# A change to a kernel

A Trainium2 kernel in raw Bass. Each change is traced through the code before it is run; then its result is given, and at the end why.

## The inputs

From the reference program:

~~~python
D_MODEL = 1024
BATCH = 1
SEQ = 256
DEPTH = 2
GRID_W = 64
CTX_LEN = 256
HEAD_DIM = 64
A_HEADS = 8
A_KV_HEADS = 2
A_GROUP = A_HEADS // A_KV_HEADS
B_HEADS = 4
C_GROUPS = 4
C_GROUP_DIM = 64
C_WIDTH = C_GROUPS * C_GROUP_DIM
POOL_WINDOWS = (2, 4, 8, 16)
NA_WIN_ROWS = 8
NA_WIN_COLS = 16
Q_BLOCK = 128
ROPE_THETA = 10000.0
AXIS_ROPE_DIM = HEAD_DIM // 2
N_BRANCHES = 3
D_FF = 2816
N_EXPERTS = 8
TOP_K = 2
D_FF_EXPERT = 3584
N_DENSE_LAYERS = (DEPTH + 1) // 2
N_MOE_LAYERS = DEPTH // 2
EPS = 1e-6
A_Q = A_HEADS * HEAD_DIM
A_KV = A_KV_HEADS * HEAD_DIM
B_W = B_HEADS * HEAD_DIM
IN_SPLITS = (A_Q, A_KV, A_KV, B_W, B_W, B_W, C_WIDTH, N_BRANCHES * D_MODEL)
IN_COLS = sum(IN_SPLITS)
kernel_name = "hybrid_parallel_gqa_natten_pool_moe_diffusion"
_drawn_inputs = setup_inputs
def setup_inputs(seed: int = 0) -> dict:
    key = jax.random.key(seed)
    ks = jax.random.split(key, 32)
    f32 = jnp.float32
    D = D_MODEL
    def nrm(k, shape, scale):
        return jax.random.normal(k, shape, f32) * scale
    return {
        "x": nrm(ks[0], (BATCH, SEQ, D), 1.0),
        "c": nrm(ks[1], (BATCH, D), 1.0),
        "ctx": nrm(ks[2], (BATCH, CTX_LEN, D), 1.0),
        "c_ctx": nrm(ks[3], (D,), 1.0),
        "w_mod": nrm(ks[4], (DEPTH, D, 6 * D), 0.5 * D ** -0.5),
        "b_mod": nrm(ks[5], (DEPTH, 6 * D), 0.02),
        "norm1_g": 1.0 + nrm(ks[6], (DEPTH, D), 0.02),
        "norm2_g": 1.0 + nrm(ks[7], (DEPTH, D), 0.02),
        "w_in": nrm(ks[8], (DEPTH, D, IN_COLS), D ** -0.5),
        "q_norm_g": 1.0 + nrm(ks[9], (DEPTH, HEAD_DIM), 0.02),
        "k_norm_g": 1.0 + nrm(ks[10], (DEPTH, HEAD_DIM), 0.02),
        "na_rel_bias": nrm(ks[11], (DEPTH, B_HEADS, 2 * NA_WIN_ROWS - 1, 2 * NA_WIN_COLS - 1), 0.5),
        "pool_w": nrm(ks[12], (DEPTH, C_GROUPS, C_GROUP_DIM, C_GROUP_DIM), C_GROUP_DIM ** -0.5),
        "pool_scale": 1.0 + nrm(ks[13], (DEPTH, C_WIDTH), 0.1),
        "w_branch_a": nrm(ks[14], (DEPTH, A_Q, D), A_Q ** -0.5),
        "w_branch_b": nrm(ks[15], (DEPTH, B_W, D), B_W ** -0.5),
        "w_branch_c": nrm(ks[16], (DEPTH, C_WIDTH, D), C_WIDTH ** -0.5),
        "w_out": nrm(ks[17], (DEPTH, D, D), D ** -0.5),
        "ffn_w1": nrm(ks[18], (N_DENSE_LAYERS, D, D_FF), D ** -0.5),
        "ffn_w3": nrm(ks[19], (N_DENSE_LAYERS, D, D_FF), D ** -0.5),
        "ffn_w2": nrm(ks[20], (N_DENSE_LAYERS, D_FF, D), D_FF ** -0.5),
        "router_w": nrm(ks[21], (N_MOE_LAYERS, D, N_EXPERTS), D ** -0.5),
        "router_b": nrm(ks[22], (N_MOE_LAYERS, N_EXPERTS), 0.01),
        "moe_w1": nrm(ks[23], (N_MOE_LAYERS, N_EXPERTS, D, D_FF_EXPERT), D ** -0.5),
        "moe_w3": nrm(ks[24], (N_MOE_LAYERS, N_EXPERTS, D, D_FF_EXPERT), D ** -0.5),
        "moe_w2": nrm(ks[25], (N_MOE_LAYERS, N_EXPERTS, D_FF_EXPERT, D), D_FF_EXPERT ** -0.5),
        "final_g": 1.0 + nrm(ks[26], (D,), 0.02),
    }
def setup_inputs(seed=0):
    import zlib
    import numpy as np
    out = dict(_drawn_inputs(seed))
    spreads = {}
    factors = {'norm1_g': 7.039,
     'norm2_g': 3.814,
     'q_norm_g': 8.0,
     'k_norm_g': 8.0,
     'na_rel_bias': 5.724,
     'router_b': 4.63,
     'final_g': 2.79}
    for name, (base, spread) in spreads.items():
        noise = np.random.default_rng([zlib.crc32(name.encode()), seed]).standard_normal(out[name].shape)
        drawn = base * np.exp(spread * noise) if base else spread * noise
        out[name] = __import__('jax').numpy.asarray(drawn.astype(out[name].dtype))
    for name, factor in factors.items():
        out[name] = (out[name] * factor).astype(out[name].dtype)
    return out
~~~

## The kernel

This version passes the check below. Parts that the changes do not touch are left out, as marked.

~~~python
from contextlib import ExitStack
import numpy as np
import concourse.bass as bass
from concourse import mybir
F32 = mybir.dt.float32
F32R = mybir.dt.float32r
I32 = mybir.dt.int32
ALU = mybir.AluOpType
ACT = mybir.ActivationFunctionType
AX = mybir.AxisListType.X
P = 128
D = 1024
DC = D // P
S = 256
T = 2 * S
CTX, LAT = 0, 1
DEPTH = 2
HD = 64
GRID_W = 64
# ... lines 20 to 23 left out
N_EXPERTS = 8
F_EXPERT = 3584
GROUPS = F_EXPERT // 256
SLOTS = 96
PASSES = -(-S // SLOTS)
# ... lines 29 to 35 stand in the diff
_at = 0
for _name, _n in (("ident", P), ("ones", P), ("perm", P), ("before", P), ("blk2", 2), ("cos", S), ("sin", S),
                  ("wmask", GRID_W), ("iota", PASSES * SLOTS), ("lower", 64), ("eps", 1)):
# ... lines 39 to 122 left out
def last_fill(slab):
    kind = slab[0]
    if kind == "mod":
        return slab
    if kind == "in":
        _, layer, s = slab
# ... lines 129 to 136 left out
    if kind in ("w1", "w3"):
        return slab + (1,)
    return ("down", slab[1], slab[2], 1)
EXPERT_SLABS = []
# ... lines 141 to 152 stand in the diff
        def at(name, kb, shape, dt=F32):
            return nc.alloc_sbuf_tensor_at(name, shape, dt, offset=base + -(-int(kb * 1024) // 32) * 32)
        def sem(name):
            return ctx.enter_context(nc.semaphore(name))
# ... lines 157 to 183 left out
        DT = at("DT", 164, [P, 2, T])
        H_NEW = at("H_NEW", 168, [P, 4, T])
# ... lines 186 to 192 stand in the diff
                        ("rms", 4), ("rrms", 4), ("qks", 40), ("qkr", 40), ("gq8", 1),
                        ("mx", 48), ("nm", 48), ("rs", 48), ("ri", 48), ("t1", S)):
            kb = -(-kb * 1024 // 32) * 32 / 1024
# ... lines 196 to 210 stand in the diff
        RANK, SEL, EX, W, POS, POS1, NSEL = (at(n, 149.5 + i / 8, [P, 2, 8]) for i, n in enumerate(
            ("RANK", "SEL", "EX", "W", "POS", "POS1", "NSEL")))
# ... lines 213 to 224 left out
        ident, ones, eps = const("ident"), const("ones"), const("eps")
        MOD = [small["mod0"], small["mod1"]]
        def mod_vec(layer, part, chunk, stream):
            col = (part * DC + chunk) * 2 + (1 - stream)
            return MOD[layer][:, col:col + 1]
        bank = [psum(f"bank{i}", [P, 512]) for i in range(BANKS)]
        turned = [psum(f"turned{i}", [P, 512]) for i in range(2)]
        pv_bank = psum("pv_bank", [P, 512])
# ... lines 233 to 240 left out
        cond_ready, cond_zeroed = sem("cond_ready"), sem("cond_zeroed")
# ... lines 242 to 265 left out
        ex_ready = sem("ex_ready")
        sel_ready, counts_ready = sem("sel_ready"), sem("counts_ready")
# ... lines 268 to 276 stand in the diff
        def acc(key):
            return bank[FILLS[key] % BANKS]
        def wait_full(eng, key):
            n = FILLS[key]
            eng.wait_ge(full[n % BANKS], n // BANKS + 1)
        def wait_taken(eng, key):
            n = FILLS[key]
            eng.wait_ge(free[n % BANKS], n // BANKS + 1)
        def freed(key):
            return free[FILLS[key] % BANKS]
        def slab_size(key):
            return PART_CHUNKS[key[1]] * 256 if key[0] == "w2" else SLAB
        def x_range(layer):
            return (0, T) if layer == 0 else (S, T)
        def streams_of(layer):
# ... lines 292 to 297 stand in the diff
            most = eng.value_load(MAXI[0:1, 0:1], min_val=0, max_val=S)
            with eng.If(most > SLOTS):
                with eng.Fori(0, N_EXPERTS) as e:
                    count = eng.value_load(COUNT[0:1, bass.ds(e, 1)], min_val=0, max_val=S)
                    for again in range(1, PASSES):
                        i = e * (PASSES - 1) + (N_EXPERTS + again - 1)
                        with eng.If(count > SLOTS * again):
                            body(e, i, again)
                            eng.wait_ge(x_added, i * 4 + 4)
                            eng.sem_inc(step_over, 1)
                        with eng.Else():
                            skip()
        block = ctx.enter_context(nc.Block())
        @block.sync
        def _(sp):
            def slab_source(key):
                kind = key[0]
# ... lines 315 to 322 left out
                _, part, i = key
# ... lines 324 to 326 left out
            def load_slab(n, key):
                if n >= RING:
                    before = order[n - RING]
                    if is_split(before):
                        sp.wait_ge(lo_ready, SPLITS[before] + 1)
                    else:
                        wait_full(sp, last_fill(before))
                dst = ring[n % RING].rearrange("p k n -> p (k n)")[:, 0:slab_size(key)]
                sp.dma_start(dst, slab_source(key)).then_inc(slab_in[n % RING], 16)
            order = list(SLABS)
            sp.dma_start(VEC[:], a["vecs"]).then_inc(vecs_in, 16)
            for n in range(2):
                load_slab(n, order[n])
            sp.dma_start(XT[:].rearrange("p k n -> p (k n)"), a["xt"]).then_inc(x_in, 16)
            sp.dma_start(CONST[:], a["consts"]).then_inc(consts_in, 16)
# ... lines 342 to 367 stand in the diff
                expert_head(e)
                expert_rest(e, i)
            overflow_steps(sp, overflow, lambda: [sp.sem_inc(s, 16 * ROUNDS) for s in moe_in])
            sp.wait_ge(out_ready, DC)
            sp.dma_start(a["out"], OUT[:].rearrange("p k n -> p (k n)")).then_inc(out_done, 16)
            sp.wait_ge(out_done, 16)
        @block.gpsimd
        def _(pool):
            pool.dma_start(POOL[:].rearrange("p a g n -> p (a g n)"), a["pool_mat"]).then_inc(pool_in, 16)
            lo_of = iter(SPLITS)
            def low_part():
# ... lines 379 to 385 left out
                nc.gpsimd.tensor_tensor(lo, raw, hi.bitcast(F32), ALU.subtract).then_inc(lo_ready, 1)
            def h_low_parts(key):
                for c in range(DC):
                    pool.wait_ge(h_hi_ready[key], c + 1)
                    nc.gpsimd.tensor_tensor(H_LO[:, c, :], H_NEW[:, c % 4, :], H_HI[:, c, :].bitcast(F32),
                                            ALU.subtract).then_inc(h_lo_ready[key], 1)
# ... lines 392 to 411 left out
            for part, n in enumerate(PART_CHUNKS):
                for s in range(n // 2):
                    low_part()
                    for m in range(2):
                        pool.wait_ge(hid_hi_ready, q + 1)
                        nc.gpsimd.tensor_tensor(HID_LO[:, 2 * s + m, :], HID[:, q % 4, :],
                                                HID_HI[:, 2 * s + m, :].bitcast(F32), ALU.subtract)\
                            .then_inc(hid_lo_ready, 1)
                        q += 1
                    low_part()
# ... lines 422 to 427 stand in the diff
                n = FILLS[key]
                if n >= BANKS:
                    pe.wait_ge(free[n % BANKS], n // BANKS)
                return bank[n % BANKS]
# ... lines 432 to 441 left out
            mm = nc.tensor.matmul
            def piece(parts, *at):
                return [t[at] for t in parts]
            def products(out, lhs, rhs, start, stop):
                if len(lhs) == 1:
                    return mm(out, lhs[0], rhs[0], start=start, stop=stop)
                mm(out, lhs[0], rhs[0], start=start, stop=False)
                mm(out, lhs[0], rhs[1], start=False, stop=False)
                return mm(out, lhs[1], rhs[0], start=False, stop=stop)
# ... lines 451 to 457 left out
            def chain(out, pairs):
                last = len(pairs) - 1
                for k, (lhs, rhs) in enumerate(pairs):
                    ins = mm(out, lhs, rhs, start=k == 0, stop=k == last)
                return ins
# ... lines 463 to 541 left out
            def qk_norm(layer):
                tq = 4 if layer == 0 else 2
                out = fill(("qkstat", layer))
                for j in range(5):
                    pe.wait_ge(qk_sq[layer], j + 1)
                    for t in range(tq if j < 4 else 4):
                        col = 2 * (j * tq + t)
# ... lines 549 to 553 left out
                for j in range(5):
# ... lines 555 to 557 left out
                    for t in range(tq if j < 4 else 4):
                        col = 2 * (j * tq + t)
# ... lines 560 to 575 left out
            def attention(layer):
                units = attention_units(layer)
                c_lat = lat_col(layer)
                def scores(u):
                    branch, h, stream = units[u]
                    q, p0, k, _, _ = place(branch, h)
                    col = c_lat if stream == LAT else 0
# ... lines 583 to 612 left out
                def values(u):
                    branch, h, stream = units[u]
                    _, p0, _, vcol, _ = place(branch, h)
# ... lines 616 to 691 left out
            def feed_forward():
                later = list(MOD_IN_FFN)
                done = 0
                for part, n in enumerate(PART_CHUNKS):
# ... lines 696 to 710 left out
                    pe.wait_ge(hid_lo_ready, done)
# ... lines 712 to 722 left out
            def route():
# ... lines 724 to 732 left out
                for i in range(4):
                    out = fill(("turn", i))
                    t, half = divmod(i, 2)
# ... lines 736 to 741 left out
                mm(out[:, 0:8], const("before"), SEL[:, 0, :], start=True, stop=True)
                mm(out[:, 8:16], ones, SEL[:, 0, :], start=True, stop=False)
# ... lines 744 to 754 stand in the diff
                    for c in range(4):
                        for t in range(2):
                            ins = mm(gath[b][:, SLOTS * c:SLOTS * c + SLOTS],
                                     HTOK[:, t, P * (4 * b + c):P * (4 * b + c) + P], ONEHOT[:, t, :],
                                     start=t == 0, stop=t == 1)
                    ins.then_inc(gathered, 1)
# ... lines 761 to 811 stand in the diff
            pe.wait_ge(cond_ready, 1)
            pe.wait_ge(consts_in, 16)
# ... lines 814 to 830 left out
                wait_taken(pe, ("turn", i))
            pe.wait_ge(counts_ready, 2)
# ... lines 833 to 840 stand in the diff
            for c in range(DC):
                pe.wait_ge(sq_ready["final"], c + 1)
                for t in range(2):
                    ins = mm(out[:, t:t + 1], SQ[:, c % 2, P * t:P * t + P], ones[:, 0:1],
                             start=c == 0 and t == 0, stop=c == DC - 1, skip_group_check=True)
# ... lines 846 to 853 left out
        def _(act):
            af = nc.scalar.activation
            hi_of = iter(SPLITS)
            def high_part():
# ... lines 858 to 864 left out
                af(hi, raw, ACT.Copy).then_inc(hi_ready, 1)
            def squares(key, lo, hi, src_ready):
                src_ready()
                for c in range(DC):
# ... lines 869 to 873 left out
                    af(SQ[:, c % 2, 0:hi - lo], XT[:, c, lo:hi], ACT.Square).then_inc(sq_ready[key], 1)
            def norm(key, lo, hi, src_ready):
# ... lines 876 to 887 left out
                def h_rounded(c):
                    act.wait_ge(h_ready[key], 2 * (c + 1))
                    af(H_HI[:, c, :], H_NEW[:, c % 4, :], ACT.Copy).then_inc(h_hi_ready[key], 1)
                for c in range(DC):
# ... lines 892 to 895 left out
                    for n, stream in enumerate((CTX, LAT) if lo == 0 else (LAT,)):
                        col = 2 * c + (1 - stream)
# ... lines 898 to 904 left out
            def in_proj(layer):
# ... lines 906 to 910 left out
                for m in range(2):
                    key = ("in", layer, ("bq", m))
                    wait_full(act, key)
                    af(BQ[:, m, 0:nq], acc(key)[:, 0:nq], ACT.Copy, scale=HD ** -0.5).then_inc(freed(key), 1)
                if layer == 0:
                    high_part()
                for m in range(2):
                    key = ("in", layer, ("bk", m))
                    wait_full(act, key)
                    af(BK[:, m, :], acc(key)[:], ACT.Copy).then_inc(freed(key), 1)
# ... lines 921 to 932 left out
            def qk_norm(layer):
                lo, hi = x_range(layer)
                tq = 4 if layer == 0 else 2
                for j in range(5):
# ... lines 937 to 940 left out
                    af(SQ[:, j % 2, 0:n], QK[:, j, 0:n], ACT.Square).then_inc(qk_sq[layer], 1)
# ... lines 942 to 945 left out
            def attention(layer):
                units = attention_units(layer)
                def exps(u):
# ... lines 949 to 952 left out
                    for t in range(2):
                        col = 2 * u + t
                        if stream == LAT:
                            key = ("score", layer, u, t)
                            src, n = acc(key)[:], T
                        else:
                            key = ("score", layer, u, 0)
                            src, n = acc(key)[:, S * t:S * t + S], S
# ... lines 961 to 972 left out
                def result(u):
# ... lines 974 to 976 left out
                    col = lat_col(layer) if stream == LAT else 0
# ... lines 978 to 991 left out
            def pooling(layer):
                nq = S * len(streams_of(layer))
                for p in range(2):
                    key = ("pool", layer, p)
                    wait_full(act, key)
                    af(DT[:, p, 0:nq], acc(key)[:, 0:nq], ACT.Copy).then_inc(freed(key), 1)
# ... lines 998 to 1003 left out
            def merge(layer):
                nq = S * len(streams_of(layer))
                for j in range(4):
                    for b in range(3):
                        for m in range(2):
# ... lines 1009 to 1013 left out
                            af(GATE[:, i, 0:nq], acc(key)[:, 0:nq], ACT.Sigmoid).then_inc(freed(key), 1)
                        if layer == 0 and 3 * j + b < 10:
                            high_part()
            def feed_forward():
                before = None
                q = 0
                for part, n in enumerate(PART_CHUNKS):
                    for s in range(n // 2):
                        for m in range(2):
# ... lines 1023 to 1026 left out
                            af(SILU[:, m, :], acc(key)[:], ACT.Silu).then_inc(freed(key), 1)
                        before = ("w3", part, s)
                        high_part()
                        for m in range(2):
                            wait_taken(act, before + (m,))
                            af(HID_HI[:, 2 * s + m, :], HID[:, q % 4, :], ACT.Copy).then_inc(hid_hi_ready, 1)
                            q += 1
                        high_part()
                    for j in range(4 if part < len(PART_CHUNKS) - 1 else 2):
# ... lines 1036 to 1055 stand in the diff
               vec("cond").rearrange("p (k n) -> p k n", n=2), ACT.Silu).then_inc(cond_ready, 1)
            act.wait_ge(consts_in, 16)
            for layer in L:
                if layer == 0:
                    norm((0, 1), 0, T, lambda: act.wait_ge(x_in, 16))
                else:
                    norm((1, 1), 0, T, lambda: wait_taken(act, ("down", 2, 3, 1)))
# ... lines 1063 to 1074 left out
            act.wait_ge(routed, 1)
            af(EX[:], R1[:], ACT.Exp).then_inc(ex_ready, 1)
# ... lines 1077 to 1083 stand in the diff
                if c >= 2:
                    act.wait_ge(sq_used["final"], c - 1)
                af(SQ[:, c % 2, 0:S], XT[:, c, S:T], ACT.Square).then_inc(sq_ready["final"], 1)
            act.wait_ge(sq_used["final"], DC)
            af(small["rms"][:, 0:2], bank[0][:, 0:2], ACT.Sqrt, scale=1.0 / D, bias=eps)\
                .then_inc(final_rms, 1)
        @block.vector
        def _(dve):
# ... lines 1092 to 1097 left out
            def mod(n):
                rows = slice(32 * (n % 4), 32 * (n % 4) + 32)
                wait_full(dve, ("mod", n))
                v.tensor_copy(small["modrow"][rows, :], acc(("mod", n))[rows, 0:256]).then_inc(freed(("mod", n)), 1)
# ... lines 1102 to 1107 left out
                src = acc(key)[:, 0:2 * P].rearrange("p (m q r) -> p q m r", m=2, q=4)[:, :, :, 0:2]
                b = VEC[:, lo:lo + 8].rearrange("p (q m) -> p q m", q=4).unsqueeze(3).to_broadcast([P, 4, 2, 2])
                v.tensor_tensor(MOD[layer][:, 16 * g:16 * g + 16].rearrange("p (q m r) -> p q m r", q=4, m=2),
                                src, b, ALU.add).then_inc(freed(key), 1)
            def scale(layer, w):
# ... lines 1113 to 1116 left out
                v.scalar_tensor_tensor(
                    small[f"scale{w}"][:].rearrange("p (a b) -> p a b", b=2),
                    MOD[layer][:, 16 * part:16 * part + 16].rearrange("p (a b) -> p a b", b=2),
                    1.0, g, ALU.add, ALU.mult).then_inc(scale_ready, 1)
            def norm(key, lo, hi):
# ... lines 1122 to 1124 left out
                v.reciprocal(small["rrms"][:, 0:tiles], small["rms"][:, 0:tiles]).then_inc(rrms_ready[key], 1)
                wait_full(dve, ("bcast", key))
                streams = 2 if lo == 0 else 1
                for c in range(DC):
                    if c >= 2:
                        dve.wait_ge(h_ready[key], streams * (c - 1))
                    v.tensor_tensor(TMP[:, c % 2, 0:hi - lo], XT[:, c, lo:hi], acc(("bcast", key))[:, 0:hi - lo],
                                    ALU.mult).then_inc(tmp_ready[key], 1)
                dve.wait_ge(tmp_ready[key], DC)
                dve.sem_inc(freed(("bcast", key)), 1)
# ... lines 1135 to 1158 left out
            def qk_norm(layer):
# ... lines 1160 to 1165 left out
                v.reciprocal(small["qkr"][:, 0:cols], small["qks"][:, 0:cols]).then_inc(qk_rrms[layer], 1)
# ... lines 1167 to 1173 left out
                for j in range(5):
# ... lines 1175 to 1178 left out
                    v.tensor_tensor(small["t1"][:], acc(key)[:, 0:S], const("sin"), ALU.mult).then_inc(freed(key), 1)
# ... lines 1180 to 1182 left out
                    v.tensor_tensor(x, x, small["t1"][:], ALU.add).then_inc(qk_ready[layer], 1)
                    dve.wait_ge(qk_ready[layer], j + 1)
            def attention(layer):
                units = attention_units(layer)
                def maxima(u):
                    branch, h, stream = units[u]
                    for t in range(2):
                        col = 2 * u + t
                        if stream == LAT:
                            key = ("score", layer, u, t)
                            wait_full(dve, key)
                            src = acc(key)[:]
                            if branch == "B":
                                link(v.tensor_tensor(acc(key)[:, S:T], acc(key)[:, S:T], BIAS[:, t, h, :], ALU.add))
                        else:
# ... lines 1198 to 1200 left out
                            src = acc(key)[:, S * t:S * t + S]
                        ins = v.reduce_max(small["mx"][:, col:col + 1], src, AX)
                    link(ins)
                    v.tensor_scalar(small["nm"][:, 2 * u:2 * u + 2], small["mx"][:, 2 * u:2 * u + 2], -1.0, None,
                                    ALU.mult).then_inc(nm_ready[layer], 1)
# ... lines 1206 to 1231 left out
            def merge(layer):
                nq = S * len(streams_of(layer))
                for j in range(4):
                    for b in range(3):
                        for m in range(2):
# ... lines 1237 to 1241 left out
                            if b == 0:
                                v.tensor_tensor(dst, g, acc(key)[:, 0:nq], ALU.mult).then_inc(freed(key), 1)
# ... lines 1244 to 1276 left out
            def route():
# ... lines 1278 to 1281 left out
                dve.sem_inc(freed(("logit",)), 1)
                mine = lg[:].unsqueeze(3).to_broadcast([P, 2, 8, 8])
                other = lg[:].unsqueeze(2).to_broadcast([P, 2, 8, 8])
                low = const("lower").rearrange("p (a b) -> p a b", a=8).unsqueeze(1).to_broadcast([P, 2, 8, 8])
# ... lines 1286 to 1294 left out
                for i in range(4):
                    key = ("turn", i)
                    wait_full(dve, key)
                    t, half = divmod(i, 2)
                    v.tensor_copy(HTOK[:, t, 512 * half:512 * half + 512], acc(key)[:]).then_inc(freed(key), 1)
# ... lines 1300 to 1305 left out
                src = acc(("prefix",))
# ... lines 1307 to 1310 left out
                dve.sem_inc(freed(("prefix",)), 1)
# ... lines 1312 to 1314 left out
            def expert(e, i, again=0):
                iota = const("iota")[:, SLOTS * again:SLOTS * (again + 1)]
                for t in range(2):
                    pos = POS[:, t, bass.ds(e, 1)]
                    v.tensor_scalar(ONEHOT[:, t, :], iota, pos, None, ALU.is_equal)
                for t in range(2):
# ... lines 1321 to 1347 stand in the diff
            for layer in L:
                scale(layer, 1)
# ... lines 1350 to 1361 left out
                    feed_forward()
            route()
# ... lines 1364 to 1371 stand in the diff
            v.reciprocal(small["rrms"][:, 0:2], small["rms"][:, 0:2]).then_inc(rrms_ready["final"], 1)
            dve.wait_ge(tmp_ready["final"], 1)
            lo = VEC_COLS["final"][0]
            for c in range(DC):
                v.scalar_tensor_tensor(OUT[:, c, :], XT[:, c, S:T], VEC[:, lo + c:lo + c + 1], bank[1][:, 0:S],
                                       ALU.mult, ALU.mult).then_inc(out_ready, 1)
def constants():
# ... lines 1379 to 1398 left out
    col = p % GRID_W
# ... lines 1400 to 1413 left out
    return c, np.ascontiguousarray(pool)
def slabs(w):
    k, n = w.shape
    w = w.reshape(k // P, P, n // 256, 256).transpose(2, 1, 0, 3)
# ... lines 1418 to 1424 stand in the diff
           moe_w1, moe_w3, moe_w2, final_g):
    a = {}
    heads = np.array([h for j in range(4) for h in (j, 4 + j)])
    cols = (heads[:, None] * HD + np.arange(HD)).reshape(-1)
    w_in = np.concatenate([w_in[:, :, cols], w_in[:, :, 512:]], axis=2)
# ... lines 1430 to 1432 left out
    a["w_proj"] = np.concatenate([slabs(w) for w in proj])
    a["w_out"] = np.concatenate([slabs(w) for w in w_out])
    a["ffn_w1"], a["ffn_w3"] = slabs(ffn_w1[0]), slabs(ffn_w3[0])
    f0 = 0
# ... lines 1437 to 1445 stand in the diff
    a["xt"] = np.ascontiguousarray(xt).reshape(P, DC * T)
    vecs = np.zeros((P, N_VEC), np.float32)
# ... lines 1448 to 1487 left out
~~~

## The check

Each version is built for the chip and then run in the instruction-level simulator with its race detector on. The run must end, and the outputs must be finite and agree with the reference within bounds. A version can fail by a data race, a semaphore race, a deadlock, NaN or inf, wrong values, a read of memory that it has not written, or a refusal by the build. The simulator fills memory that was never written with NaN and refuses most reads of bytes that still belong to an earlier tile.

## Change 1, to the kernel above

~~~diff
--- before.py
+++ after.py
@@ -29,7 +29,9 @@
 EPS = 1e-6
 SLAB = 2048
 RING = 3
-MOE_RING = 14
+MOE_RING = 7
+MOE_SPLIT = 3
+LO_DVE = 3
 BANKS = 5
 MASKED = -1e30
 CONST_COLS = {}
@@ -141,12 +143,12 @@
 for _g in range(GROUPS):
     EXPERT_SLABS += [("up", _g, 0), ("up", _g, 1)]
     if _g:
-        EXPERT_SLABS.append(("down", _g - 1, 0))
-EXPERT_SLABS.append(("down", GROUPS - 1, 0))
+        EXPERT_SLABS.append(("down", _g - 1))
+EXPERT_SLABS.append(("down", GROUPS - 1))
 EXPERT_AT = {k: n for n, k in enumerate(EXPERT_SLABS)}
 N_EXPERT_SLABS = len(EXPERT_SLABS)
 ROUNDS = N_EXPERT_SLABS // MOE_RING
-assert ROUNDS * MOE_RING == N_EXPERT_SLABS
+assert ROUNDS * MOE_RING == N_EXPERT_SLABS and N_EXPERT_SLABS % MOE_SPLIT == 0
 def build(nc, a):
     with ExitStack() as ctx:
         base = -(-nc.sbuf_base // 32) * 32
@@ -186,7 +188,6 @@
         PW = at("PW", 188, [P, 2, P])
         CONST = at("CONST", 189, [P, N_CONST])
         VEC = at("VEC", 195, [P, N_VEC])
-        moe_slab = [at(f"moe_slab{i}", 8 * i, [P, SLAB]) for i in range(MOE_RING)]
         kb = 195 + N_VEC * 4 / 1024
         small = {}
         for name, n in (("cond", 32 * DC), ("modrow", 256), ("mod0", 96), ("mod1", 96), ("scale1", 2 * DC), ("scale2", 2 * DC),
@@ -196,15 +197,20 @@
             small[name] = at(f"s_{name}", kb, [P, n])
             kb += n * 4 / 1024
         assert kb <= 207, kb
-        HTOK = at("HTOK", 160, [P, 2, D])
-        HE = at("HE", 168, [P, DC, SLOTS])
-        YE = at("YE", 171, [P, DC, SLOTS])
-        GE = at("GE", 174, [P, 2, 2, SLOTS])
-        SE = at("SE", 176, [P, 2, 2, SLOTS])
-        YTOK = at("YTOK", 178, [SLOTS, D])
-        ONEHOT = at("ONEHOT", 182, [P, 2, SLOTS])
-        WEIGHTED = at("WEIGHTED", 183, [P, 2, SLOTS])
-        SCATTER = at("SCATTER", 184, [SLOTS, S])
+        moe_slab = [at(f"moe_slab{i}", 8 * i, [P, 4, 512]) for i in range(MOE_RING)]
+        moe_hi = [at(f"moe_hi{i}", 56 + 8 * i, [P, 4, 512], F32R) for i in range(MOE_SPLIT)]
+        moe_lo = [at(f"moe_lo{i}", 80 + 8 * i, [P, 4, 512], F32R) for i in range(MOE_SPLIT)]
+        HTOK = at("HTOK", 152, [P, 2, D])
+        HE_HI = at("HE_HI", 160, [P, DC, SLOTS], F32R)
+        HE_LO = at("HE_LO", 163, [P, DC, SLOTS], F32R)
+        SE = at("SE", 166, [SLOTS, 2, 256])
+        GT = at("GT", 168, [SLOTS, 2, 256])
+        GE_HI = at("GE_HI", 170, [P, 2, 2, SLOTS], F32R)
+        GE_LO = at("GE_LO", 171.5, [P, 2, 2, SLOTS], F32R)
+        YTOK = at("YTOK", 173, [SLOTS, D])
+        ONEHOT = at("ONEHOT", 177, [P, 2, SLOTS])
+        WEIGHTED = at("WEIGHTED", 178, [P, 2, SLOTS])
+        SCATTER = at("SCATTER", 179, [SLOTS, S])
         R1 = at("R1", 148, [P, 2, 8])
         CMP = at("CMP", 148.25, [P, 2, 8, 8])
         CMP2 = at("CMP2", 149, [P, 2, 8, 8])
@@ -268,9 +274,11 @@
         moe_in = [sem(f"moe_in{i}") for i in range(MOE_RING)]
         onehot_ready, gathered, he_ready = sem("onehot_ready"), sem("gathered"), sem("he_ready")
         weights_turned, scatter_ready = sem("weights_turned"), sem("scatter_ready")
-        up_full, se_ready, ge_ready, down_done = sem("up_full"), sem("se_ready"), sem("ge_ready"), sem("down_done")
-        ye_dve, ye_act = sem("ye_dve"), sem("ye_act")
-        y_turned, ytok_dve, ytok_act = sem("y_turned"), sem("ytok_dve"), sem("ytok_act")
+        moe_hi_ready, moe_lo_dve, moe_lo_pool = sem("moe_hi_ready"), sem("moe_lo_dve"), sem("moe_lo_pool")
+        slab_used = sem("slab_used")
+        se_ready, gt_ready, ge_turned = sem("se_ready"), sem("gt_ready"), sem("ge_turned")
+        ge_hi_ready, ge_lo_ready, he_lo_ready = sem("ge_hi_ready"), sem("ge_lo_ready"), sem("he_lo_ready")
+        ytok_dve, ytok_act = sem("ytok_dve"), sem("ytok_act")
         scattered, x_added = sem("scattered"), sem("x_added")
         step_over = sem("step_over")
         out_ready, out_done = sem("out_ready"), sem("out_done")
@@ -292,6 +300,21 @@
             return (CTX, LAT) if layer == 0 else (LAT,)
         def lat_col(layer):
             return S if layer == 0 else 0
+        def wait_expert_slab(eng, k, i):
+            eng.wait_ge(moe_in[k % MOE_RING], i * (16 * ROUNDS) + 16 * (k // MOE_RING + 1))
+        def wait_slab_used(eng, k, i):
+            eng.wait_ge(slab_used, i * N_EXPERT_SLABS + k + 1)
+        def moe_low_part(eng, engine, k, i, blocks, done):
+            eng.wait_ge(moe_hi_ready, i * N_EXPERT_SLABS + k + 1)
+            wait_expert_slab(eng, k, i)
+            n = k % MOE_SPLIT
+            engine.tensor_tensor(moe_lo[n][:, blocks, :], moe_slab[k % MOE_RING][:, blocks, :],
+                                 moe_hi[n][:, blocks, :].bitcast(F32), ALU.subtract).then_inc(done, 1)
+        up = [bank[0], bank[1]]
+        down = [bank[2], bank[3]]
+        gath = [bank[4], turned[0]]
+        ge_bank = turned[1]
+        wt_bank = pv_bank
         def overflow_steps(eng, body, skip):
             eng.wait_ge(x_added, N_EXPERTS * 4)
             eng.wait_ge(counts_ready, 2)
@@ -342,26 +365,29 @@
             for n in range(2, len(order)):
                 load_slab(n, order[n])
             def expert_load(k, e):
-                kind, g, w = EXPERT_SLABS[k]
-                src = a[("moe_w1", "moe_w3")[w] if kind == "up" else "moe_w2"]
-                sp.dma_start(moe_slab[k % MOE_RING][:],
-                             src[bass.ds(e * (GROUPS * P) + g * P, P), :]).then_inc(moe_in[k % MOE_RING], 16)
+                kind, g = EXPERT_SLABS[k][:2]
+                if kind == "up":
+                    src, row, n = a["moe_up"], g * 2 * P + EXPERT_SLABS[k][2] * P, GROUPS * 2 * P
+                else:
+                    src, row, n = a["moe_w2"], g * P, GROUPS * P
+                sp.dma_start(moe_slab[k % MOE_RING][:].rearrange("p k n -> p (k n)"),
+                             src[bass.ds(e * n + row, P), :]).then_inc(moe_in[k % MOE_RING], 16)
             def expert_head(e):
                 for k in range(MOE_RING):
                     expert_load(k, e)
-            def wait_used(k, i):
-                kind, g, _ = EXPERT_SLABS[k]
-                sp.wait_ge(up_full if kind == "up" else down_done, i * GROUPS + g + 1)
+            def wait_split(k, i):
+                sp.wait_ge(moe_lo_dve, i * N_EXPERT_SLABS + k + 1)
+                sp.wait_ge(moe_lo_pool, i * N_EXPERT_SLABS + k + 1)
             def expert_rest(e, i):
                 for k in range(MOE_RING, N_EXPERT_SLABS):
-                    wait_used(k - MOE_RING, i)
+                    wait_split(k - MOE_RING, i)
                     expert_load(k, e)
             wait_full(sp, ("out", 1, 3, 1))
             expert_head(0)
             with sp.Fori(0, N_EXPERTS - 1) as e:
                 expert_rest(e, e)
                 for k in range(MOE_RING):
-                    wait_used(N_EXPERT_SLABS - MOE_RING + k, e)
+                    wait_split(N_EXPERT_SLABS - MOE_RING + k, e)
                     expert_load(k, e + 1)
             expert_rest(N_EXPERTS - 1, N_EXPERTS - 1)
             def overflow(e, i, again):
@@ -422,6 +448,12 @@
                 for j in range(4 if part < len(PART_CHUNKS) - 1 else 2):
                     low_part()
             assert next(lo_of, None) is None
+            def expert(e, i, again=0):
+                for k in range(N_EXPERT_SLABS):
+                    moe_low_part(pool, nc.gpsimd, k, i, slice(LO_DVE, 4), moe_lo_pool)
+            with pool.Fori(0, N_EXPERTS) as e:
+                expert(e, e)
+            overflow_steps(pool, expert, lambda: pool.sem_inc(moe_lo_pool, N_EXPERT_SLABS))
         @block.tensor
         def _(pe):
             def fill(key):
@@ -744,11 +776,6 @@
                 mm(out[:, 8:16], const("before"), SEL[:, 1, :], start=False, stop=True)
                 mm(out[:, 16:24], ones, SEL[:, 0, :], start=True, stop=False)
                 filled(mm(out[:, 16:24], ones, SEL[:, 1, :], start=False, stop=True), ("prefix",))
-            up = [bank[0], bank[1]]
-            down = [bank[2], bank[3]]
-            gath = [bank[4], turned[0]]
-            wt_bank = turned[1]
-            scat = [turned[1], pv_bank]
             def expert(e, i, again=0):
                 pe.wait_ge(onehot_ready, i + 1)
                 for b in range(2):
@@ -761,51 +788,55 @@
                 for t in range(2):
                     ins = nc.tensor.transpose(wt_bank[0:SLOTS, P * t:P * t + P], WEIGHTED[:, t, :], ident)
                 ins.then_inc(weights_turned, 1)
-                def wait_slab(key):
+                def parts(key):
                     k = EXPERT_AT[key]
-                    pe.wait_ge(moe_in[k % MOE_RING], i * (16 * ROUNDS) + 16 * (k // MOE_RING + 1))
-                    return moe_slab[k % MOE_RING]
-                def up_group(g):
-                    if g == 0:
-                        pe.wait_ge(he_ready, 2 * i + 2)
-                    if g >= 2:
-                        pe.wait_ge(ge_ready, i * GROUPS + g - 1)
-                    for w in range(2):
-                        sl = wait_slab(("up", g, w))[:].rearrange("p (k n) -> p k n", k=DC)
-                        for m in range(2):
-                            col = (2 * w + m) * SLOTS
-                            ins = chain(up[g % 2][:, col:col + SLOTS],
-                                        [(sl[:, k, P * m:P * m + P], HE[:, k, :]) for k in range(DC)])
-                    ins.then_inc(up_full, 1)
+                    pe.wait_ge(moe_lo_dve, i * N_EXPERT_SLABS + k + 1)
+                    pe.wait_ge(moe_lo_pool, i * N_EXPERT_SLABS + k + 1)
+                    return moe_hi[k % MOE_SPLIT], moe_lo[k % MOE_SPLIT]
+                def up_half(g, half):
+                    w = parts(("up", g, half))
+                    for kk in range(4):
+                        k = 4 * half + kk
+                        if g == 0:
+                            pe.wait_ge(he_lo_ready, 2 * i + half + 1)
+                        ins = products(up[g % 2][0:SLOTS, :], (HE_HI[:, k, :], HE_LO[:, k, :]),
+                                       [t[:, kk, :] for t in w], k == 0, k == DC - 1)
+                    ins.then_inc(slab_used, 1)
+                def turn_hidden(g):
+                    pe.wait_ge(gt_ready, i * GROUPS + g + 1)
+                    for m in range(2):
+                        ins = nc.tensor.transpose(ge_bank[:, SLOTS * m:SLOTS * m + SLOTS],
+                                                  GT[:, g % 2, P * m:P * m + P], ident[0:SLOTS, 0:SLOTS])
+                    ins.then_inc(ge_turned, 1)
                 def down_group(g):
-                    sl = wait_slab(("down", g, 0))[:].rearrange("p (k n) -> p k n", k=2)
-                    pe.wait_ge(ge_ready, i * GROUPS + g + 1)
+                    w = parts(("down", g))
+                    pe.wait_ge(ge_lo_ready, i * GROUPS + g + 1)
                     for k in range(2):
-                        for c in range(DC):
-                            ins = mm(down[c // 4][:, SLOTS * (c % 4):SLOTS * (c % 4) + SLOTS],
-                                     sl[:, k, P * c:P * c + P], GE[:, g % 2, k, :],
-                                     start=g == 0 and k == 0 and c % 4 == 0, stop=g == GROUPS - 1 and k == 1,
-                                     skip_group_check=True)
-                    ins.then_inc(down_done, 1)
-                up_group(0)
-                for g in range(1, GROUPS):
-                    up_group(g)
-                    down_group(g - 1)
+                        for n in range(2):
+                            ins = products(down[n][0:SLOTS, :], (GE_HI[:, g % 2, k, :], GE_LO[:, g % 2, k, :]),
+                                           [t[:, 2 * k + n, :] for t in w],
+                                           g == 0 and k == 0, g == GROUPS - 1 and k == 1)
+                    ins.then_inc(slab_used, 1)
+                for g in range(GROUPS):
+                    up_half(g, 0)
+                    if g:
+                        turn_hidden(g - 1)
+                    up_half(g, 1)
+                    if g:
+                        down_group(g - 1)
+                turn_hidden(GROUPS - 1)
                 down_group(GROUPS - 1)
-                pe.wait_ge(ye_dve, i + 1)
-                pe.wait_ge(ye_act, i + 1)
-                for c in range(DC):
-                    ins = nc.tensor.transpose(gath[c // 4][0:SLOTS, P * (c % 4):P * (c % 4) + P], YE[:, c, :], ident)
-                ins.then_inc(y_turned, 1)
-                pe.wait_ge(ytok_dve, i + 1)
-                pe.wait_ge(ytok_act, i + 1)
                 pe.wait_ge(scatter_ready, i + 1)
                 for n in range(4):
+                    if n == 0:
+                        pe.wait_ge(ytok_dve, i + 1)
+                    if n == 2:
+                        pe.wait_ge(ytok_act, i + 1)
                     if n >= 2:
                         pe.wait_ge(x_added, i * 4 + n - 1)
                     for c in range(2):
                         col = P * (2 * n + c)
-                        ins = mm(scat[n % 2][:, S * c:S * c + S], YTOK[:, col:col + P], SCATTER[:],
+                        ins = mm(gath[n % 2][:, S * c:S * c + S], YTOK[:, col:col + P], SCATTER[:],
                                  start=True, stop=True)
                     ins.then_inc(scattered, 1)
                 pe.wait_ge(x_added, i * 4 + 4)
@@ -833,8 +864,8 @@
             with pe.Fori(0, N_EXPERTS) as e:
                 expert(e, e)
             def skip():
-                for s, n in ((gathered, 2), (weights_turned, 1), (up_full, GROUPS), (down_done, GROUPS),
-                             (y_turned, 1), (scattered, 4)):
+                for s, n in ((gathered, 2), (weights_turned, 1), (slab_used, N_EXPERT_SLABS), (ge_turned, GROUPS),
+                             (scattered, 4)):
                     pe.sem_inc(s, n)
             overflow_steps(pe, expert, skip)
             out = up[0]
@@ -1036,20 +1067,42 @@
                         high_part()
                 assert next(hi_of, None) is None
             def expert(e, i, again=0):
-                act.wait_ge(gathered, 2 * i + 2)
-                af(HE[:, 4:8, :], turned[0][:, 0:4 * SLOTS].rearrange("p (c n) -> p c n", c=4), ACT.Copy)\
-                    .then_inc(he_ready, 1)
+                def high(key):
+                    k = EXPERT_AT[key]
+                    wait_expert_slab(act, k, i)
+                    if k >= MOE_SPLIT:
+                        wait_slab_used(act, k - MOE_SPLIT, i)
+                    af(moe_hi[k % MOE_SPLIT][:], moe_slab[k % MOE_RING][:], ACT.Copy).then_inc(moe_hi_ready, 1)
+                def turned_hidden(g):
+                    act.wait_ge(ge_turned, i * GROUPS + g + 1)
+                    af(GE_HI[:, g % 2, :, :], ge_bank[:, 0:2 * SLOTS].rearrange("p (m n) -> p m n", m=2), ACT.Copy)\
+                        .then_inc(ge_hi_ready, 1)
+                act.wait_ge(onehot_ready, i + 1)
+                high(("up", 0, 0))
+                for b in range(2):
+                    act.wait_ge(gathered, 2 * i + b + 1)
+                    af(HE_HI[:, 4 * b:4 * b + 4, :],
+                       gath[b][:, 0:4 * SLOTS].rearrange("p (c n) -> p c n", c=4), ACT.Copy).then_inc(he_ready, 1)
+                high(("up", 0, 1))
                 act.wait_ge(weights_turned, i + 1)
-                af(SCATTER[:], turned[1][0:SLOTS, 0:S], ACT.Copy).then_inc(scatter_ready, 1)
+                af(SCATTER[:], wt_bank[0:SLOTS, 0:S], ACT.Copy).then_inc(scatter_ready, 1)
                 for g in range(GROUPS):
-                    act.wait_ge(up_full, i * GROUPS + g + 1)
-                    af(SE[:, g % 2, :, :], bank[g % 2][:, 0:2 * SLOTS].rearrange("p (m n) -> p m n", m=2), ACT.Silu)\
-                        .then_inc(se_ready, 1)
-                act.wait_ge(down_done, i * GROUPS + GROUPS)
-                af(YE[:, 4:8, :], bank[3][:, 0:4 * SLOTS].rearrange("p (c n) -> p c n", c=4), ACT.Copy)\
-                    .then_inc(ye_act, 1)
-                act.wait_ge(y_turned, i + 1)
-                af(YTOK[:, 512:1024], turned[0][0:SLOTS, :], ACT.Copy).then_inc(ytok_act, 1)
+                    if g:
+                        if g >= 2:
+                            high(("down", g - 1))
+                        turned_hidden(g - 1)
+                    if g + 1 < GROUPS:
+                        high(("up", g + 1, 0))
+                    wait_slab_used(act, EXPERT_AT["up", g, 1], i)
+                    af(SE[:, g % 2, :], up[g % 2][0:SLOTS, 0:256], ACT.Silu).then_inc(se_ready, 1)
+                    if g + 1 < GROUPS:
+                        high(("up", g + 1, 1))
+                    if g == 0:
+                        high(("down", 0))
+                high(("down", GROUPS - 1))
+                turned_hidden(GROUPS - 1)
+                wait_slab_used(act, N_EXPERT_SLABS - 1, i)
+                af(YTOK[:, 512:1024], down[1][0:SLOTS, :], ACT.Copy).then_inc(ytok_act, 1)
             act.wait_ge(vecs_in, 16)
             act.wait_ge(cond_zeroed, 1)
             af(small["cond"][:].rearrange("p (k n) -> p k n", n=32)[:, :, 0:2],
@@ -1077,7 +1130,8 @@
             with act.Fori(0, N_EXPERTS) as e:
                 expert(e, e)
             def skip():
-                for s, n in ((he_ready, 1), (scatter_ready, 1), (se_ready, GROUPS), (ye_act, 1), (ytok_act, 1)):
+                for s, n in ((moe_hi_ready, N_EXPERT_SLABS), (he_ready, 2), (scatter_ready, 1), (se_ready, GROUPS),
+                             (ge_hi_ready, GROUPS), (ytok_act, 1)):
                     act.sem_inc(s, n)
             overflow_steps(act, expert, skip)
             for c in range(DC):
@@ -1321,27 +1375,45 @@
                     ins = v.tensor_scalar(WEIGHTED[:, t, :], iota, POS[:, t, bass.ds(e, 1)],
                                           W[:, t, bass.ds(e, 1)], ALU.is_equal, ALU.mult)
                 ins.then_inc(onehot_ready, 1)
-                dve.wait_ge(gathered, 2 * i + 1)
-                v.tensor_copy(HE[:, 0:4, :], bank[4][:, 0:4 * SLOTS].rearrange("p (c n) -> p c n", c=4))\
-                    .then_inc(he_ready, 1)
+                def low(key):
+                    moe_low_part(dve, v, EXPERT_AT[key], i, slice(0, LO_DVE), moe_lo_dve)
+                def turned_hidden(g):
+                    dve.wait_ge(ge_hi_ready, i * GROUPS + g + 1)
+                    v.tensor_tensor(GE_LO[:, g % 2, :, :], ge_bank[:, 0:2 * SLOTS].rearrange("p (m n) -> p m n", m=2),
+                                    GE_HI[:, g % 2, :, :].bitcast(F32), ALU.subtract).then_inc(ge_lo_ready, 1)
+                low(("up", 0, 0))
+                for b in range(2):
+                    dve.wait_ge(he_ready, 2 * i + b + 1)
+                    v.tensor_tensor(HE_LO[:, 4 * b:4 * b + 4, :],
+                                    gath[b][:, 0:4 * SLOTS].rearrange("p (c n) -> p c n", c=4),
+                                    HE_HI[:, 4 * b:4 * b + 4, :].bitcast(F32), ALU.subtract)\
+                        .then_inc(he_lo_ready, 1)
+                low(("up", 0, 1))
                 for g in range(GROUPS):
+                    if g:
+                        if g >= 2:
+                            low(("down", g - 1))
+                        turned_hidden(g - 1)
+                    if g + 1 < GROUPS:
+                        low(("up", g + 1, 0))
                     dve.wait_ge(se_ready, i * GROUPS + g + 1)
-                    v.tensor_tensor(GE[:, g % 2, :, :], SE[:, g % 2, :, :],
-                                    bank[g % 2][:, 2 * SLOTS:4 * SLOTS].rearrange("p (m n) -> p m n", m=2), ALU.mult)\
-                        .then_inc(ge_ready, 1)
-                dve.wait_ge(down_done, i * GROUPS + GROUPS)
-                v.tensor_copy(YE[:, 0:4, :], bank[2][:, 0:4 * SLOTS].rearrange("p (c n) -> p c n", c=4))\
-                    .then_inc(ye_dve, 1)
-                dve.wait_ge(y_turned, i + 1)
-                v.tensor_copy(YTOK[:, 0:512], bank[4][0:SLOTS, :]).then_inc(ytok_dve, 1)
+                    v.tensor_tensor(GT[:, g % 2, :], SE[:, g % 2, :], up[g % 2][0:SLOTS, 256:512], ALU.mult)\
+                        .then_inc(gt_ready, 1)
+                    if g + 1 < GROUPS:
+                        low(("up", g + 1, 1))
+                    if g == 0:
+                        low(("down", 0))
+                low(("down", GROUPS - 1))
+                turned_hidden(GROUPS - 1)
+                wait_slab_used(dve, N_EXPERT_SLABS - 1, i)
+                v.tensor_copy(YTOK[:, 0:512], down[0][0:SLOTS, :]).then_inc(ytok_dve, 1)
                 for n in range(4):
                     dve.wait_ge(scattered, 4 * i + n + 1)
                     for c in range(2):
                         x = XT[:, 2 * n + c, S:T]
-                        ins = v.scalar_tensor_tensor(x, (turned[1], pv_bank)[n % 2][:, S * c:S * c + S],
+                        ins = v.scalar_tensor_tensor(x, gath[n % 2][:, S * c:S * c + S],
                                                      mod_vec(1, 5, 2 * n + c, LAT), x, ALU.mult, ALU.add)
                     ins.then_inc(x_added, 1)
-            v.memset(small["cond"][:], 0.0).then_inc(cond_zeroed, 1)
             dve.wait_ge(vecs_in, 16)
             for n in MOD_AT_START:
                 mod(n)
@@ -1364,8 +1436,8 @@
             with dve.Fori(0, N_EXPERTS) as e:
                 expert(e, e)
             def skip():
-                for s, n in ((onehot_ready, 1), (he_ready, 1), (ge_ready, GROUPS), (ye_dve, 1), (ytok_dve, 1),
-                             (x_added, 4)):
+                for s, n in ((onehot_ready, 1), (moe_lo_dve, N_EXPERT_SLABS), (he_lo_ready, 2), (gt_ready, GROUPS),
+                             (ge_lo_ready, GROUPS), (ytok_dve, 1), (x_added, 4)):
                     dve.sem_inc(s, n)
             overflow_steps(dve, expert, skip)
             dve.wait_ge(final_rms, 1)
@@ -1418,7 +1490,7 @@
     return np.ascontiguousarray(w).reshape(n // 256, P, k // P * 256)
 def by_chunk(x):
     return x.reshape(-1, P).T
-_ORDER = ["w_mod", "w_in", "w_proj", "w_out", "ffn_w1", "ffn_w3", "ffn_w2_0", "ffn_w2_1", "ffn_w2_2", "moe_w1", "moe_w3",
+_ORDER = ["w_mod", "w_in", "w_proj", "w_out", "ffn_w1", "ffn_w3", "ffn_w2_0", "ffn_w2_1", "ffn_w2_2", "moe_up",
           "moe_w2", "xt", "vecs", "consts", "pool_mat", "pool_w", "rel_bias"]
 def layout(x, c, ctx, c_ctx, w_mod, b_mod, norm1_g, norm2_g, w_in, q_norm_g, k_norm_g, na_rel_bias, pool_w,
            pool_scale, w_branch_a, w_branch_b, w_branch_c, w_out, ffn_w1, ffn_w3, ffn_w2, router_w, router_b,
@@ -1437,9 +1509,8 @@
     for part, n in enumerate(PART_CHUNKS):
         a[f"ffn_w2_{part}"] = slabs(ffn_w2[0, P * f0:P * (f0 + n)])
         f0 += n
-    for name, w in (("moe_w1", moe_w1), ("moe_w3", moe_w3)):
-        w = w[0].reshape(N_EXPERTS, DC, P, GROUPS, 256).transpose(0, 3, 2, 1, 4)
-        a[name] = np.ascontiguousarray(w).reshape(-1, SLAB)
+    w = np.stack([moe_w1[0], moe_w3[0]]).reshape(2, N_EXPERTS, 2, 4, P, GROUPS, 256)
+    a["moe_up"] = np.ascontiguousarray(w.transpose(1, 5, 2, 4, 3, 0, 6)).reshape(-1, SLAB)
     w = moe_w2[0].reshape(N_EXPERTS, GROUPS, 2, P, D).transpose(0, 1, 3, 2, 4)
     a["moe_w2"] = np.ascontiguousarray(w).reshape(-1, SLAB)
     xt = np.concatenate([ctx[0], x[0]], axis=0).T.reshape(DC, P, T).transpose(1, 0, 2)
~~~

### Trace

1. The hunks, in order.
 - Constants: `MOE_RING` goes from 14 to 7; `MOE_SPLIT = 3` and `LO_DVE = 3` are new.
 - `EXPERT_SLABS`: down keys become 2-tuples, and the assert gains a term.
 - SBUF map: the old `moe_slab` line goes. New `moe_slab`, `moe_hi`, `moe_lo`, `HE_HI/LO`, `GT`, `GE_HI/LO`; `HTOK`, `SE`, `YTOK`, `ONEHOT`, `WEIGHTED`, `SCATTER` move.
 - Semaphores: `up_full`, `ge_ready`, `down_done`, `ye_*`, `y_turned` go; `moe_hi_ready`, `moe_lo_dve`, `moe_lo_pool`, `slab_used`, `gt_ready`, `ge_turned`, `ge_hi_ready`, `ge_lo_ready`, `he_lo_ready` arrive.
 - Helpers: slab waits, `moe_low_part`, PSUM names `up`, `down`, `gath`, `ge_bank`, `wt_bank`.
 - SP: loads from `moe_up`; ring reuse now waits for the splits.
 - Pool: a new expert loop makes block 3 of each low part.
 - PE: three-product matmuls with tokens as the stationary side, transposes of `GT`, no transpose of `YE`.
 - PE skip list.
 - ACT: high parts, `HE_HI`, `GE_HI`, `YTOK` upper half; ACT skip list.
 - DVE: low parts, `HE_LO`, `GE_LO`, `GT`, `YTOK` lower half; the hunk also deletes `v.memset(small["cond"][:], 0.0).then_inc(cond_zeroed, 1)`.
 - DVE skip list.
 - Host layout: `moe_up` replaces `moe_w1` and `moe_w3`.

2. Slab counts. `GROUPS` = 3584 / 256 = 14. There are 28 up and 14 down slabs, 42 in all. `ROUNDS` = 42 // 7 = 6, 6 * 7 = 42, and 42 % 3 = 0, so both assert terms hold. Order: up(0,0)=0, up(0,1)=1, up(1,0)=2, up(1,1)=3, down0=4, up(2,0)=5, up(2,1)=6, down1=7, and the last, down13=41.

3. SBUF map. `moe_slab` covers 0 to 56 KiB, `moe_hi` 56 to 80, `moe_lo` 80 to 104. `HTOK` is 2*1024*4 = 8 KiB at 152 to 160. `HE_HI` is 8*96*4 = 3 KiB at 160, `HE_LO` at 163 to 166, `SE` 166 to 168, `GT` 168 to 170, `GE_HI` 1.5 KiB at 170 and `GE_LO` at 171.5 to 173, `YTOK` 173 to 177, `ONEHOT` 0.75 KiB at 177, `WEIGHTED` at 178, `SCATTER` 179 to 180. None of these overlap. What else lies at 152 to 160 when `HTOK` is written is in left-out lines.

4. Does the ring deadlock? SP loads slab k ≥ 7 after `wait_split(k - 7, i)`, that is, `moe_lo_dve` and `moe_lo_pool` at i*42 + k - 6. The low part follows `moe_hi_ready`, so ACT's read is over as well. For k = 0 of expert e+1 the wait is on slab 35 of expert e, which used the same slot 0. This closes.

5. Does the order across PE, ACT and DVE cycle? ACT issues high 0, 1, then at g=0 high 2, the wait for `slab_used` ≥ 2, `SE`, high 3 (needs slab 0 used) and high 4 (needs slab 1 used). PE does up_half(0,0), up_half(0,1), up_half(1,0), turn_hidden(0), up_half(1,1), down_group(0). Turn 0 needs `GT` of g=0, which needs only `SE` of g=0.
 At g=1 ACT takes turned_hidden(0), high 5 (slab 2 used, before turn 0 on PE), then waits for slab 3. At g=2 high 7 needs slab 4, which is down_group(0), which needs `ge_lo_ready` ≥ 1 from DVE, already issued at g=1. DVE mirrors the order. At the end g=13: high(down 12), turned_hidden(12), the `SE` wait, then high(down 13)=41, needing slab 38 used. Slab 38 is down(12)'s predecessor group in order: up(13,0)=38, already used. No cycle here.

6. PSUM reuse. Could turn_hidden(1) overwrite `ge_bank` before `GE_LO` of g=0 is read? PE passes down_group(0)'s `ge_lo_ready` ≥ 1 before it, so no. Could up_half(2,0) overwrite bank 0 while DVE reads it for `GT` of g=0? turn_hidden(0) waited on `gt_ready` ≥ 1 first. Both close. `up[g % 2][0:SLOTS, :]` is 512 fp32, one bank, as the Trainium skill's PSUM page requires.

7. Operand legality. Pool's `moe_low_part` reads `moe_slab` and `moe_hi` and writes `moe_lo`, all SBUF, so the bar on GpSimd in PSUM is not met. DVE's `GE_LO` takes one PSUM input and one SBUF input, and `GT` likewise. The transpose has `GT` [96, 128] with a 96 by 96 identity into [128, 96]. These are in order.

8. Layout. `moe_up` reshapes to (w, expert, half, kk, p, group, n) and transposes to (expert, group, half, p, kk, w, n). A row is 4*2*256 = 2048 elements, and the row offset is e * (GROUPS*256) + g*256 + half*128, which matches `expert_load`. Columns 0:256 of a block are w1 and 256:512 are w3, as `SE` and `GT` use them. The order is right.

9. The deleted memset. Is it merely moved? The old DVE hunk runs from line 1321 and its minus lines include `v.memset(small["cond"][:], 0.0).then_inc(cond_zeroed, 1)`, directly before `dve.wait_ge(vecs_in, 16)`. No plus line in any hunk names `cond_zeroed` or writes `small["cond"]`. The hunk lengths agree: 14 context and 31 added lines make the stated 45, so no added line is missing.

10. Who still waits? ACT's preamble is kept: `act.wait_ge(vecs_in, 16)`, `act.wait_ge(cond_zeroed, 1)`, then the Silu that carries `.then_inc(cond_ready, 1)`. The semaphore is still made by `cond_ready, cond_zeroed = sem("cond_ready"), sem("cond_zeroed")`. Its only printed increment was the memset. With that gone it stays at 0 and ACT never passes its second instruction.

11. Is there another source? The left-out lines could hold one only if the passing version raised the semaphore twice, and the wait for 1 suits the single memset. No printed line does.

12. Spread of the stall. PE opens with `pe.wait_ge(cond_ready, 1)`, so it issues no matmul. DVE goes to `mod(n)`, whose `wait_full` needs a PE fill, and stops. SP loads its first slabs, then at n = 3 waits for `wait_full` or `lo_ready`, which depend on PE and on ACT's `hi_ready`. Pool waits on work behind the same chain. All five stop before the expert code starts. The Silu never runs, so the unzeroed columns of `cond` (30 of each 32) never reach a matmul as NaN; the stall comes first.

13. Weighing. The new expert schedule closes where printed: slab ring, bank reuse, layout and legality. The certain fault is the lost `cond_zeroed` increment, met at the second ACT instruction on every schedule and ahead of any race or value fault in the experts. The forecast is a hang in which ACT waits for `cond_zeroed` ≥ 1 for ever and PE waits behind it.

Verdict before the run: it deadlocks (chance of passing: 2 in 100).

### Result

The version deadlocked.

~~~text
DeadlockException: Deadlock detected!
simulate(): machine quiescent with 18 timeline(s) still parked — deadlock:
  core 0 I-10811: parked on SemWait { wait: SyncWait { sync_type: semaphore, id: 126, ant_name: Some("cond_zeroed"), wait_mode: sem_ge_imm, wait_value: Some(1), wait_reg: None }, receive_overhead_ns: 8 }
  core 0 I-12878: parked on SemWait { wait: SyncWait { sync_type: semaphore, id: 115, ant_name: Some("full0"), wait_mode: sem_ge_imm, wait_value: Some(1), wait_reg: None }, receive_overhead_ns: 7 }
  core 0 I-151: parked on SemWait { wait: SyncWait { sync_type: semaphore, id: 115, ant_name: Some("full0"), wait_mode: sem_ge_imm, wait_value: Some(1), wait_reg: None }, receive_overhead_ns: 0 }
[cut]
~~~

## Trying a fix

Steps 9 to 12 found this fault. Semaphore 126 in the message is `cond_zeroed`, and I-10811 is ACT's wait for 1, left without an increment by the deleted memset. Both `full0` waits for 1 follow from it, since PE fills nothing. The memset and its increment must return before DVE's `vecs_in` wait.

~~~diff
--- before.py
+++ after.py
@@ -1415,4 +1415,5 @@
                                                      mod_vec(1, 5, 2 * n + c, LAT), x, ALU.mult, ALU.add)
                     ins.then_inc(x_added, 1)
+            v.memset(small["cond"][:], 0.0).then_inc(cond_zeroed, 1)
             dve.wait_ge(vecs_in, 16)
             for n in MOD_AT_START:
~~~

DVE's first instruction again zeroes `cond` and raises `cond_zeroed` to 1, so ACT reaches the Silu and PE its first fill. The line stood there in the passing version and adds no space or count. The risk is a second fault in the expert code, which has not yet run: a race over `HTOK` at 152 KiB against left-out tiles, or over the first loads of the Pool loop. The printed waits close, so a pass is more likely than not. Chance of passing: 77 in 100.

The patched version passed the check.

The run confirms that the lost increment was the only fault this check meets; the patched version was not run on a chip. The patch cures the fault and gives up no part of the change. The cause's "must return before DVE's `vecs_in` wait" is too strict: between that wait and the `mod(n)` loop would also do. The forecast's "first loads of the Pool loop" is wrong: Pool's expert loop only subtracts, and SP loads the slabs.

## Why change 1 failed

The deciding rule comes from the code: a wait for 1 needs an increment that some engine reaches before it stops behind that same wait. Before the change, the memset stood ahead of every DVE wait on PE's fills, so nothing could hold it back.

A chip would hang too, since the Trainium skill's page on hangs lists an unsatisfiable set of semaphore waits as a cause; the failing version was not run there.

The trace in hindsight. The forecast was right. Steps 9 and 10 decided it, and both hold. Recounted: the DVE hunk has 14 context, 31 added and 13 removed lines, which fit 45 and 27; slab 35 shares slot 0 with slab 0; up(13,0) is 38. Step 5's phrase "down(12)'s predecessor group" is wrong for slab 38: it is the first up slab of group 13, and down(12) is slab 40. Its conclusion, that slab 38 is already used, stands.

Step 3 left open what else lies at 152 to 160 KiB, and step 11 left open an unseen increment. The parked wait settles step 11. The patched version passes the check, so the run met no fault in the ring, the PSUM reuse and the layout of steps 3 to 8, though it tested none of them alone. Step 12's account of Pool rests on the left-out body of `low_part`. The trace named no second fault.

To carry over. When a diff removes a line that increments a semaphore, look up every wait on that semaphore that is kept, and check that the remaining and added increments still bring it to the count waited for, and that none of those needed stands behind the wait itself.
